# A change to a kernel

A Trainium2 kernel in Tile. Each change is traced through the code before it is run; then its result is given, and at the end why.

## The reference

~~~python
import jax, jax.numpy as jnp
from jax import lax
import numpy as np
D_MODEL = 2048
BATCH = 1
SEQ = 512
DEPTH = 1
DEC_BATCH = 8
DEC_SEQ = 1
PAST_LEN = 4096
PAGE_SIZE = 128
MIX_DIM = D_MODEL
CONV_DIM = MIX_DIM // 2
CONV_GROUPS = 16
CONV_WIDTH = 3
GLA_HEADS = 4
GLA_V_DIM = MIX_DIM - CONV_DIM
GLA_QK_DIM = GLA_V_DIM // 2
GLA_DK = GLA_QK_DIM // GLA_HEADS
GLA_DV = GLA_V_DIM // GLA_HEADS
GATE_RANK = 16
GATE_TAU = 16.0
GLA_CHUNK = 64
D_FF = 5632
EPS = 1e-6
_S1 = CONV_DIM
_S2 = _S1 + CONV_DIM
_S3 = _S2 + CONV_DIM
_S4 = _S3 + GLA_QK_DIM
_S5 = _S4 + GLA_QK_DIM
_S6 = _S5 + GLA_V_DIM
_S7 = _S6 + GLA_V_DIM
IN_COLS = _S7 + GATE_RANK
kernel_name = "hybrid_shortconv_gla_convffn_step"
def rmsnorm(x, g):
    xf = x.astype(jnp.float32)
    var = jnp.mean(xf * xf, axis=-1, keepdims=True)
    return (xf * lax.rsqrt(var + EPS) * g.astype(jnp.float32)).astype(x.dtype)
def causal_dwconv(u, prev, w):
    full = jnp.concatenate([prev.astype(u.dtype), u], axis=1)
    L = u.shape[1]
    y = full[:, 0:L] * w[0]
    for tap in range(1, CONV_WIDTH):
        y = y + full[:, tap:tap + L] * w[tap]
    return y, full[:, -(CONV_WIDTH - 1):]
def pick_chunk(L):
    return GLA_CHUNK if L % GLA_CHUNK == 0 else L
def gla_chunked(q, k, v, logf, s0, chunk):
    B, L, H, DK = q.shape
    DV = v.shape[-1]
    n = L // chunk
    def blocks(t):
        return jnp.moveaxis(t.reshape((B, n, chunk) + t.shape[2:]), 1, 0)
    mask = jnp.tril(jnp.ones((chunk, chunk), dtype=bool))[None, :, :, None, None]
    def step(S, inp):
        qc, kc, vc, gc = inp
        b = jnp.cumsum(gc, axis=1)
        inter = jnp.einsum('bihk,bhkv->bihv', qc * jnp.exp(b), S)
        diff = b[:, :, None] - b[:, None, :]
        decay = jnp.exp(jnp.where(mask, diff, -jnp.inf))
        A = jnp.einsum('bihk,bjhk,bijhk->bhij', qc, kc, decay)
        intra = jnp.einsum('bhij,bjhv->bihv', A, vc)
        bC = b[:, -1]
        kdec = kc * jnp.exp(bC[:, None] - b)
        S_new = jnp.exp(bC)[..., None] * S + jnp.einsum('bjhk,bjhv->bhkv', kdec, vc)
        return S_new, inter + intra
    s_fin, o = lax.scan(step, s0, (blocks(q), blocks(k), blocks(v), blocks(logf)))
    o = jnp.moveaxis(o, 0, 1).reshape(B, L, H, DV)
    return o, s_fin
def mixer(xn, conv_prev, gla_prev, w_in, conv_w, gate_w2, gate_b, gla_norm_g, w_out, chunk):
    Bn, L, _ = xn.shape
    proj = xn @ w_in
    bg, cg, hin, q, k, v, og, glr = jnp.split(proj, [_S1, _S2, _S3, _S4, _S5, _S6, _S7], axis=-1)
    cu, conv_new = causal_dwconv(cg * hin, conv_prev, conv_w)
    ya = bg * cu
    f32 = jnp.float32
    logf = jax.nn.log_sigmoid((glr @ gate_w2 + gate_b).astype(f32)) / GATE_TAU
    qh = q.astype(f32).reshape(Bn, L, GLA_HEADS, GLA_DK) * (GLA_DK ** -0.5)
    kh = k.astype(f32).reshape(Bn, L, GLA_HEADS, GLA_DK)
    vh = v.astype(f32).reshape(Bn, L, GLA_HEADS, GLA_DV)
    lf = logf.reshape(Bn, L, GLA_HEADS, GLA_DK)
    o, s_new = gla_chunked(qh, kh, vh, lf, gla_prev.astype(f32), chunk)
    var = jnp.mean(o * o, axis=-1, keepdims=True)
    o = o * lax.rsqrt(var + EPS) * gla_norm_g.astype(f32).reshape(GLA_HEADS, GLA_DV)
    yb = (o.reshape(Bn, L, GLA_V_DIM) * jax.nn.silu(og.astype(f32))).astype(xn.dtype)
    out = jnp.concatenate([ya, yb], axis=-1) @ w_out
    return out, conv_new, s_new
def conv_ffn(xn, prev, w_up, conv_w, conv_b, w_down):
    u, v = jnp.split(xn @ w_up, 2, axis=-1)
    cu, new = causal_dwconv(u, prev, conv_w)
    h = jax.nn.silu(cu + conv_b) * v
    return h @ w_down, new
def trunk(x, conv_prev, gla_prev, ffn_prev, norm_mix_g, w_in, conv_w, gate_w2, gate_b,
          gla_norm_g, w_out, norm_ffn_g, w_up, ffn_conv_w, ffn_conv_b, w_down, final_norm_g):
    chunk = pick_chunk(x.shape[1])
    convs, glas, ffns = [], [], []
    for l in range(DEPTH):
        m, c_new, s_new = mixer(rmsnorm(x, norm_mix_g[l]), conv_prev[l], gla_prev[l], w_in[l],
                                conv_w[l], gate_w2[l], gate_b[l], gla_norm_g[l], w_out[l], chunk)
        x = x + m
        f, f_new = conv_ffn(rmsnorm(x, norm_ffn_g[l]), ffn_prev[l], w_up[l], ffn_conv_w[l],
                            ffn_conv_b[l], w_down[l])
        x = x + f
        convs.append(c_new)
        glas.append(s_new)
        ffns.append(f_new)
    return rmsnorm(x, final_norm_g), jnp.stack(convs), jnp.stack(glas), jnp.stack(ffns)
def setup_inputs(seed: int = 0) -> dict:
    key = jax.random.key(seed)
    ks = jax.random.split(key, 20)
    nrm = jax.random.normal
    f32 = jnp.float32
    return {
        "x_prompt": nrm(ks[0], (BATCH, SEQ, D_MODEL), f32),
        "x_sample": nrm(ks[1], (DEC_BATCH, DEC_SEQ, D_MODEL), f32),
        "state_conv": nrm(ks[2], (DEPTH, DEC_BATCH, CONV_WIDTH - 1, CONV_DIM), f32),
        "state_gla": 0.5 * nrm(ks[3], (DEPTH, DEC_BATCH, GLA_HEADS, GLA_DK, GLA_DV), f32),
        "state_ffn_conv": nrm(ks[4], (DEPTH, DEC_BATCH, CONV_WIDTH - 1, D_FF), f32),
        "norm_mix_g": 1.0 + 0.02 * nrm(ks[5], (DEPTH, D_MODEL), f32),
        "w_in": nrm(ks[6], (DEPTH, D_MODEL, IN_COLS), f32) * D_MODEL ** -0.5,
        "conv_w": nrm(ks[7], (DEPTH, CONV_WIDTH, CONV_DIM), f32) * CONV_WIDTH ** -0.5,
        "gate_w2": nrm(ks[8], (DEPTH, GATE_RANK, GLA_QK_DIM), f32) * GATE_RANK ** -0.5,
        "gate_b": 0.1 * nrm(ks[9], (DEPTH, GLA_QK_DIM), f32),
        "gla_norm_g": 1.0 + 0.02 * nrm(ks[10], (DEPTH, GLA_V_DIM), f32),
        "w_out": nrm(ks[11], (DEPTH, MIX_DIM, D_MODEL), f32) * MIX_DIM ** -0.5,
        "norm_ffn_g": 1.0 + 0.02 * nrm(ks[12], (DEPTH, D_MODEL), f32),
        "w_up": nrm(ks[13], (DEPTH, D_MODEL, 2 * D_FF), f32) * D_MODEL ** -0.5,
        "ffn_conv_w": nrm(ks[14], (DEPTH, CONV_WIDTH, D_FF), f32) * CONV_WIDTH ** -0.5,
        "ffn_conv_b": 0.02 * nrm(ks[15], (DEPTH, D_FF), f32),
        "w_down": nrm(ks[16], (DEPTH, D_FF, D_MODEL), f32) * D_FF ** -0.5,
        "final_norm_g": 1.0 + 0.02 * nrm(ks[17], (D_MODEL,), f32),
    }
def reference(x_prompt, x_sample, state_conv, state_gla, state_ffn_conv, norm_mix_g, w_in,
              conv_w, gate_w2, gate_b, gla_norm_g, w_out, norm_ffn_g, w_up, ffn_conv_w,
              ffn_conv_b, w_down, final_norm_g):
    dt = x_prompt.dtype
    zero_conv = jnp.zeros((DEPTH, BATCH, CONV_WIDTH - 1, CONV_DIM), dt)
    zero_gla = jnp.zeros((DEPTH, BATCH, GLA_HEADS, GLA_DK, GLA_DV), jnp.float32)
    zero_ffn = jnp.zeros((DEPTH, BATCH, CONV_WIDTH - 1, D_FF), dt)
    y_prompt, conv_p, gla_p, ffn_p = trunk(
        x_prompt, zero_conv, zero_gla, zero_ffn, norm_mix_g, w_in, conv_w, gate_w2, gate_b,
        gla_norm_g, w_out, norm_ffn_g, w_up, ffn_conv_w, ffn_conv_b, w_down, final_norm_g)
    y_sample, conv_s, gla_s, ffn_s = trunk(
        x_sample, state_conv, state_gla, state_ffn_conv, norm_mix_g, w_in, conv_w, gate_w2,
        gate_b, gla_norm_g, w_out, norm_ffn_g, w_up, ffn_conv_w, ffn_conv_b, w_down, final_norm_g)
    return (y_prompt, y_sample, conv_p, gla_p, ffn_p, conv_s, gla_s, ffn_s)
_drawn_inputs = setup_inputs
def setup_inputs(seed=0):
    import zlib
    import numpy as np
    out = dict(_drawn_inputs(seed))
    spreads = {}
    factors = {'gla_norm_g': 8.0, 'norm_ffn_g': 2.92, 'ffn_conv_b': 6.702, 'final_norm_g': 2.827}
    for name, (base, spread) in spreads.items():
        noise = np.random.default_rng([zlib.crc32(name.encode()), seed]).standard_normal(out[name].shape)
        drawn = base * np.exp(spread * noise) if base else spread * noise
        out[name] = __import__('jax').numpy.asarray(drawn.astype(out[name].dtype))
    for name, factor in factors.items():
        out[name] = (out[name] * factor).astype(out[name].dtype)
    return out
~~~

## The kernel

This version passes the check below. Parts that the changes do not touch are left out, as marked.

~~~python
from collections import deque
from contextlib import ExitStack
import concourse.bass as bass
import concourse.tile as tile
from concourse import mybir
from concourse.masks import make_identity
from concourse._compat import with_exitstack
F32 = mybir.dt.float32
F32R = mybir.dt.float32r
U8 = mybir.dt.uint8
AF = mybir.ActivationFunctionType
ALU = mybir.AluOpType
PSUM = bass.MemoryType.PSUM
DRAM = bass.MemoryType.DRAM
P = 128
D = 2048
KD = D // P
NP = 512
NS = 8
T = NP + NS
HT = T // 2
# ... lines 22 to 24 left out
FF = 5632
NF = FF // P
# ... lines 27 to 38 left out
):
# ... lines 40 to 42 left out
    w_in, w_out, w_up, w_down = w_in[0], w_out[0], w_up[0], w_down[0]
    cp = ctx.enter_context(tc.tile_pool(name="consts", bufs=1))
    wp = ctx.enter_context(tc.tile_pool(name="weights", bufs=3))
    tp = ctx.enter_context(tc.tile_pool(name="tmp", bufs=8))
    dp = ctx.enter_context(tc.tile_pool(name="scratch", bufs=1, space=DRAM))
# ... lines 48 to 71 left out
    def tmp():
        return tp.tile([P, T + 2], F32, tag="t", name="t")
    def two(ap):
        return ap.rearrange("p (a b) -> p a b", a=2)
# ... lines 76 to 94 left out
    def split(src, hi, lo, scale=None):
        if scale is None:
            nc.scalar.activation(hi, src, AF.Copy)
            nc.vector.tensor_tensor(lo, src, hi.bitcast(F32), op=ALU.subtract)
        else:
            nc.scalar.activation(hi, src, AF.Copy, scale=scale)
            nc.vector.scalar_tensor_tensor(
                lo, src, scale, hi.bitcast(F32), op0=ALU.mult, op1=ALU.subtract
            )
    def halves(t):
        return t[:, :HT], t[:, HT:T]
    def mm3(outs, lhs, acts, first, last):
        wh, wl = lhs
        xh, xl = acts
# ... lines 109 to 115 stand in the diff
            return
        while queue:
            try:
                next(queue[0])
                return
            except StopIteration:
                queue.popleft()
    def drain():
        while soon or queue:
            tick()
    def new_mm():
        return [mmp.tile([P, 512], F32, tag="mm", name="mm") for _ in range(2)]
    def span(ps, w, acts, k0, pk0, nk, nkt):
        outs = [x[:, :HT] for x in ps]
        for k in range(k0, k0 + nk):
            mm3(outs, (w[0][:, k - pk0, :], w[1][:, k - pk0, :]), acts[k], k == 0, k == nkt - 1)
    def group(w, c0, acts):
        ps = new_mm()
        ws = [piece(w, k0, 8, c0, P) for k0 in (0, 8)]
# ... lines 135 to 140 stand in the diff
    ones = cp.tile([P, P], F32, name="ones")
    nc.vector.memset(ones, 1.0)
    eps_t = cp.tile([P, 1], F32, name="eps_t")
    nc.vector.memset(eps_t, EPS)
    actx = ctx.enter_context(ExitStack())
    bigA = actx.enter_context(tc.tile_pool(name="bigA", bufs=1, side="right"))
    bctx = ctx.enter_context(ExitStack())
    b12p = bctx.enter_context(tc.tile_pool(name="b12", bufs=1))
    def pair_tiles(pool, tag):
        return [pool.tile([P, T], F32R, tag=f"{tag[0]}{s}{tag[1:]}", name=tag[0] + s) for s in "hl"]
    xa, xw = [], {}
    for k in range(KD):
        if k < KD // 2:
            if k % 2 == 0:
                b11 = pair_tiles(bigA, f"b{k // 2}")
                b12 = pair_tiles(b12p, f"c{k // 2}")
            xa.append([(halves(x)[k % 2], halves(y)[k % 2]) for x, y in zip(b11, b12)])
        else:
            xw[0, k], xw[1, k] = pair_tiles(bigA, f"x{k}")
            xa.append([halves(xw[i, k]) for i in range(2)])
    xT_d = dp.tile([KD, P, T], F32, name="xT_d")
    x1_d = dp.tile([KD, P, T], F32, name="x1_d")
# ... lines 163 to 168 stand in the diff
    stc = cp.tile([P, 8, 16], F32, name="stc")
    stf = cp.tile([P, NF, 16], F32, name="stf")
    R = cp.tile([P, T], F32, name="R")
    glr = cp.tile([P, T], F32, tag="glr", name="glr")[:32, :]
    gmix, gffn, gb, gng, cw = (
        par[:, 0:16], par[:, 16:32], par[:, 32:36], par[:, 36:44], par[:, 44:68]
    )
    fcw, fcb = parf[:, 0 : 3 * NF], parf[:, 3 * NF : 4 * NF]
    def ptt(out, a, b, op):
        nc.gpsimd.tensor_tensor(out, a, b, op=op)
    def newton(r, v, t, eng):
        eng.tensor_tensor(t, r, r, op=ALU.mult)
        eng.tensor_tensor(t, t, v, op=ALU.mult)
        eng.tensor_scalar(t, t, -0.5, 1.5, op0=ALU.mult, op1=ALU.add)
        eng.tensor_tensor(r, r, t, op=ALU.mult)
    def rsqrt(src, n, v, r, t, eng):
        nc.scalar.activation(v, src, AF.Identity, scale=1.0 / n, bias=eps_t)
        nc.scalar.activation(r, v, AF.Ln)
        nc.scalar.activation(r, r, AF.Exp, scale=-0.5)
# ... lines 188 to 403 left out
    def bank():
# ... lines 405 to 408 left out
    def conv_tap(c, z, w, taps, j, bias=None):
        tap = w[:, 2 * taps + j : 2 * taps + j + 1]
# ... lines 411 to 414 left out
    def conv_rest(c, z, w, taps, j, st):
        tap = lambda i: w[:, i * taps + j : i * taps + j + 1]
        for i in (1, 0):
            nc.vector.scalar_tensor_tensor(
                c[:, :NP], z[:, i : i + NP], tap(i), c[:, :NP], op0=ALU.mult, op1=ALU.add
            )
            nc.vector.scalar_tensor_tensor(
                c[:, NP:T], st[:, i::2], tap(i), c[:, NP:T], op0=ALU.mult, op1=ALU.add
            )
# ... lines 424 to 442 left out
        nc.scalar.activation(out, out, AF.Exp, scale=-0.5)
# ... lines 444 to 446 left out
        for _ in rsqrt_rest(rsqrt_sums(src), n, out):
            pass
    zp = actx.enter_context(tc.tile_pool(name="zpads", bufs=1, side="right"))
    yt1 = actx.enter_context(tc.tile_pool(name="yt1", bufs=1, side="right"))
# ... lines 451 to 455 left out
    def next_z():
        zcount[0] += 1
        return zpad[zcount[0] % 2]
    def keep_last(z, j, n, new_p, new_s, get=None):
        jj = j % n
        if jj == 0:
            last[0] = zp.tile([P, 10, n], F32, tag=f"last{n}", name="last", bufs=2)
        if get:
            nc.scalar.activation(last[0][:, :, jj], z[:, NP:], AF.Copy)
        else:
            nc.gpsimd.tensor_copy(last[0][:, :, jj], z[:, NP:])
        if jj == n - 1:
            lt, c0 = last[0], (j - n + 1) * P
            def out():
                ps = (get or bank)()
                nc.tensor.transpose(
                    ps[: 10 * n, :P], lt.rearrange("p r j -> p (r j)"), idn
                )
                flat = zp.tile([110, P], F32, tag="flat", name="flat", bufs=2)
                nc.scalar.activation(flat[: 10 * n, :], ps[: 10 * n, :P], AF.Copy)
                for r in range(10):
                    dst = new_p[0, 0, r] if r < 2 else new_s[0, r - 2, 1]
                    (nc.gpsimd if get else nc.sync).dma_start(
                        dst[c0 : c0 + n * P].rearrange("(j p) -> j p", p=P),
                        flat[r * n : (r + 1) * n, :],
                    )
            soon.append(lambda: None)
            soon.append(out)
    def minus(out, ps, x):
        nc.vector.scalar_tensor_tensor(out, ps, -1.0, x, op0=ALU.mult, op1=ALU.subtract)
    def add(out, x, y):
        nc.vector.tensor_tensor(out, x, y, op=ALU.add)
    def sub(out, x, y):
        nc.vector.tensor_tensor(out, x, y, op=ALU.subtract)
# ... lines 490 to 492 left out
    slots = [None] * KD
    forms_d, xd = {"wo": g_d}, {}
    def load_form(kind, c, j):
        home = (7 * c + j) % 8
        parts_ = []
        for x in range(2):
            tiles = []
            for q in range(2):
                t = slots[2 * home + q].tile(
                    [P, T], F32R, tag=f"y{'hl'[x]}{2 * home + q}", name="form"
                )
                first = kind == "wo" or c == 0 and x == 1
                (nc.gpsimd if first else nc.sync).dma_start(
                    two(t.bitcast(F32)),
                    forms_d[kind][c][PLACE[ORDER[j]], x, 2 * q : 2 * q + 2].rearrange(
                        "i p c -> p i c"
                    ),
                )
                tiles += halves(t)
            parts_.append(tiles)
        xd[kind, c, ORDER[j]] = list(zip(*parts_))
    def stored(src, dst, hi):
        hi = hi[:, : src.shape[1]]
        split(src, hi.bitcast(F32R), src.bitcast(F32R))
        for d, x in zip(dst, (hi, src)):
            if len(d.shape) == 3:
# ... lines 519 to 524 stand in the diff
        sub(t1, b11, b12)
        minus(t2, t1, b22)
        sub(t3, b22, b12)
# ... lines 528 to 540 stand in the diff
        def mixed_done(k, y):
            if k % 2 == 0:
                return
            he, dst, i = even.pop(k - 1), g_d[k // 8], k // 2 % 4
            t21, t34 = pair_sums(he, y)
            for src, f in ((halves(he)[0], 6), (t21, 0), (t34, 2), (y, 4)):
                n = 1 if f == 6 else 2
                stored(src, [dst[f : f + n, x, i] for x in range(2)], tmp())
        def conv_tile(j):
            ps = group(w_in, 1024 + j * P, xa)
            cgr = tmp()
            evac(ps, cgr[:, :T])
            ps = group(w_in, 2048 + j * P, xa)
            hr = tmp()
            evac(ps, hr[:, :T])
            z = next_z()
            ptt(z[:, 2:], cgr[:, :T], hr[:, :T], ALU.mult)
            keep_last(z, j, 8, new_conv_p, new_conv_s)
            c = conv(z, cw, 8, j, stc[:, j, :])
            ps = group(w_in, j * P, xa)
            bgr, ya = tmp(), mixed(j)
            evac(ps, bgr[:, :T])
# ... lines 563 to 569 stand in the diff
            nc.gpsimd.memset(qm, 0.0)
            sel = gp.tile([P, NS], F32, name="sel")
            nc.gpsimd.memset(sel, 0.0)
            for j in range(4):
                nc.gpsimd.affine_select(
                    out=sel, in_=sel, compare_op=ALU.not_equal, fill=1.0,
                    base=-32 * j, pattern=[[-1, NS]], channel_multiplier=1,
                )
            w2s = gp.tile([32, 512], F32, name="w2s")
# ... lines 579 to 581 left out
            def v_rows(v, vt, d, c0, n):
                pb = bank()
# ... lines 584 to 598 left out
            def gla_head(h, q, k, vt):
# ... lines 600 to 780 left out
                sq, sq2, ro = tmp(), tmp(), tmp()
                nc.scalar.activation(sq[:, :T], o[:, 0, :], AF.Square)
                nc.scalar.activation(sq2[:, :T], o[:, 1, :], AF.Square)
                ptt(sq[:, :T], sq[:, :T], sq2[:, :T], ALU.add)
                yield
                rsqrt_wide(sq[:, :T], DV, ro[:, :T])
                yield
                yield
                for d in range(2):
                    nc.vector.scalar_tensor_tensor(
                        o[:, d, :], o[:, d, :], gng[:, 2 * h + d : 2 * h + d + 1], ro[:, :T],
                        op0=ALU.mult, op1=ALU.mult,
                    )
# ... lines 794 to 799 stand in the diff
                ps = group(w_in, 3072 + h * P, xa) if h else first[1]
                assert done[0] >= h - 1
                q = gp.tile([P, T], F32, tag="qk", name="q", bufs=5)
                for o, p, rr in zip(halves(q), ps, halves(R)):
                    nc.vector.scalar_tensor_tensor(
                        o, p[:, :HT], QSCALE, rr, op0=ALU.mult, op1=ALU.mult
                    )
                vt = gp.tile([P, 4, DV], F32, tag="vt", name="vt", bufs=2)
                v = []
                for d in range(2):
                    ps = group(w_in, 4096 + h * DV + d * P, xa)
                    t = gp.tile([P, T], F32, tag="v", name="v", bufs=2)
                    evac(ps, t)
                    v.append(t)
                    soon.append(lambda t=t, vt=vt, d=d: v_rows(t, vt, d, 0, 4))
                soon.append(lambda v=v, h=h: v_samples(v, h))
                queue.append(gla_head(h, q, k, vt))
# ... lines 817 to 829 stand in the diff
            evac(ps, og[:, :T])
# ... lines 831 to 857 stand in the diff
    def weights(source, dma7):
        raw, s = {}, wxp.tile([P, 1024], F32, tag="s", name="s", bufs=1)
        loads = []
        for m, k in ((1, 1), (2, 1), (2, 2), (1, 2)):
            w = (wp if m == 1 else wxr).tile(
                [P, 1024], F32, tag="raw", name="raw", bufs=m + 2
            )
            src = source(m, k)
            loads.append((w.rearrange("p (k c) -> p k c", k=src.shape[1]), src))
            raw[m, k] = w
        for x in loads[:3]:
            nc.sync.dma_start(*x)
        def plus(out, x, y):
            return lambda: nc.vector.tensor_tensor(out, x, y, op=ALU.add)
        def dma_plus(out, x):
            return lambda: nc.gpsimd.dma_start(out, x, accum_op=ALU.add)
        src = {
            1: raw[1, 1], 2: raw[1, 2], 3: s, 4: raw[2, 2], 5: s, 6: s, 7: raw[2, 1],
        }
        sums = {
            5: plus(s, raw[2, 2], raw[2, 1]), 6: plus(s, s, raw[1, 1]), 3: plus(s, s, raw[1, 2]),
        }
        if not dma7:
            sums[7] = plus(raw[2, 1], raw[2, 1], raw[1, 1])
        return dict(
# ... lines 883 to 898 stand in the diff
        def sum_next():
            if i + 1 < len(order):
                kind, at, r = order[i + 1]
                if r in state[kind, at]["sums"]:
                    state[kind, at]["sums"][r]()
        if i >= len(order):
            return
        in_place = i + 1 < len(order) and order[i + 1][2] == 6
        kind, at, r = order[i]
        src = state[kind, at]["src"][r]
        his[i] = wp.tile([P, 1024], F32R, tag="hi", name="hi")
        nc.scalar.activation(his[i], src, AF.Copy)
        if not in_place:
            sum_next()
        los[i] = wp.tile([P, 1024], F32R, tag="lo", name="lo")
        nc.vector.tensor_tensor(los[i], src, his[i].bitcast(F32), op=ALU.subtract)
# ... lines 915 to 921 stand in the diff
        kind, at, r = order[i]
        st = state[kind, at]
        b = BANK[r]
        if b not in st["bank"]:
            st["bank"][b] = mm_bank()[:, :HT]
        wh, wl = (x.rearrange("p (k c) -> p k c", k=8) for x in (his.pop(i), los.pop(i)))
        for k in range(8):
            xh, xl = xq[INPUT[r], k]
            for j, (w, x) in enumerate(((wh, xh), (wh, xl), (wl, xh))):
                nc.tensor.matmul(
                    st["bank"][b], w[:, k, :], x, start=b not in st["used"] and k == 0 and j == 0,
                    stop=k == 7 and j == 2, skip_group_check=True,
                )
        st["used"].add(b)
    def copied(st, b):
        st["bank"][b] = bank()[:, :HT]
        st["used"].add(b)
        nc.scalar.activation(st["bank"][b], st["bank"]["a"], AF.Copy)
    def up_finish(i):
        kind, (t,), r = order[i]
        st = state[kind, (t,)]
        bk = st["bank"]
# ... lines 944 to 948 left out
        elif r == 5:
            st["c"] = tmp()[:, :HT]
            nc.scalar.activation(st["c"], bk["c"], AF.Copy)
        elif r == 7:
            st["v"] = tmp()
            add(st["v"][:, HT:T], bk["a"], st["c"])
        elif r == 4:
            nc.scalar.activation(st["v"][:, :HT], bk["a"], AF.Copy)
        z1, z2 = st["z"][:, 2 : 2 + HT], st["z"][:, 2 + HT : 2 + T]
        if r == 2 and t < 2:
            nc.scalar.activation(z1, bk["e"], AF.Copy)
        elif r == 2:
            nc.vector.tensor_tensor(z1, bk["e"], R[:, :HT], op=ALU.mult)
        elif r == 3:
# ... lines 963 to 968 stand in the diff
        d = 0 if t else 5
        yield d
        x = z[:, 2 : 2 + T] if t < 2 else v[:, :T]
        nc.vector.tensor_tensor(x, x, R, op=ALU.mult)
        yield d + 0.5
        c = tmp()
        conv_tap(c, z, fcw, NF, t, fcb[:, t : t + 1])
        conv_rest(c, z, fcw, NF, t, stf[:, t, :])
        yield d + 1.5
        s = tmp()
        nc.scalar.activation(s[:, :T], c[:, :T], AF.Silu)
        keep_last(
            z, t, 11, new_ffn_p, new_ffn_s,
            lambda: seeded["f"][:, :512] if t == NF - 1 else mm_bank(),
        )
        if t < 2:
            yield d + 3
            nc.vector.tensor_tensor(v[:, :T], v[:, :T], R, op=ALU.mult)
        yield d + 3.5
        h = tmp()[:, :T]
        nc.vector.scalar_tensor_tensor(h, v[:, :T], -1.0, s[:, :T], op0=ALU.mult, op1=ALU.mult)
        if t >= NF - CH:
            yield d + 4.5
            stored(h, hl_d[t - NF + CH], fh())
            return
        if t % 2 == 0:
            even[t] = h
            return
        he, dst = even.pop(t - 1), f_d[t // 8]
        i = t // 2 % 4
        yield 7
        t21, t34 = pair_sums(he, h)
        yield 8.5
        stored(halves(he)[0], [dst[6, x, i] for x in range(2)], fh())
        yield 10.5
        stored(t21, [dst[0:2, x, i] for x in range(2)], fh())
        yield 11.5
        stored(t34, [dst[2:4, x, i] for x in range(2)], tmp())
        yield 14
        stored(h, [dst[4:6, x, i] for x in range(2)], fh())
    def fh():
        return wxp.tile([P, T], F32, tag="fh", name="fh")
    f_d = [dp.tile([7, 2, 4, P, HT], F32, name=f"f_d{c}") for c in range(NCD)]
    forms_d["down"] = f_d
    hl_d = [[dp.tile([P, T], F32, name=f"h{s}_d{t}") for s in "hl"] for t in range(CH)]
    even = {}
    def two_banks(name):
# ... lines 1016 to 1026 stand in the diff
    def load_residual(g):
        new_sums(g)
        for q in range(4):
            nc.gpsimd.dma_start(two(acc[g, q]), rows_of(xT_d, "wo", g, q))
    def add_residual(g):
        for q in range(4):
            nc.gpsimd.dma_start(
                two(acc[g, q]), rows_of(x1_d, "down", g, q), accum_op=ALU.add
            )
    def load_last():
        for i in range(CH):
            ts = pair_tiles(bigA, f"b{i}")
            for t, d in zip(ts, hl_d[i]):
# ... lines 1040 to 1045 left out
    def chunk_product(i):
        kind, (c, g), r = order[i]
        st = state[kind, (c, g)]
# ... lines 1049 to 1063 left out
    def chunk_finish(i):
        kind, (c, g), r = order[i]
        st = state[kind, (c, g)]
        bk = st["bank"]
        def onto(q, b, op=ALU.add):
            a = two(acc[g, q])
            if kind == "down" and c == 0 and (q, b) not in ((1, "f"), (3, "a")):
                scale = 1.0 if op == ALU.add else -1.0
                nc.scalar.activation(a, inner(bk[b]), AF.Copy, scale=scale)
            else:
                nc.vector.tensor_tensor(a, a, inner(bk[b]), op=op)
        if r in (1, 6):
            b = "e" if r == 1 else "f"
            bk[b] = seeded.pop(b) if b in seeded else two_banks(b)
            st["used"].add(b)
            nc.scalar.activation(inner(bk[b]), inner(bk["a"]), AF.Copy)
        if r == 6:
            onto(1, "c")
            onto(3, "c", ALU.subtract)
        elif r == 2:
            onto(0, "e")
        elif r == 7:
            onto(3, "a", ALU.subtract)
        elif r == 3:
# ... lines 1088 to 1108 stand in the diff
            a, m = acc[g, q], first_tile("wo", g, q // 2)
            kept = a
            if g == NG - 1 and q in (1, 2):
                kept = tmp()[:, :T]
                nc.scalar.activation(kept, a, AF.Copy)
            nc.sync.dma_start(rows_of(x1_d, "wo", g, q), two(kept))
            xg[q] = tmp()[:, :T]
            for j in range(2):
                nc.scalar.activation(
                    halves(xg[q])[j], halves(a)[j], AF.Copy, scale=gffn[:, m + j : m + j + 1]
# ... lines 1119 to 1126 left out
        def out(f, t):
            if f == 7 or g == NG - 1:
                split(t, *form(f, g))
            else:
                hi = tmp()[:, :T]
                split(t, hi.bitcast(F32R), t.bitcast(F32R))
                for d, x in zip((t_d[f - 4, g, 0], t_d[f - 4, g, 1]), (hi, t)):
                    nc.sync.dma_start(d, x)
# ... lines 1135 to 1144 left out
        t1, t2 = xg[0], tmp()[:, :T]
# ... lines 1146 to 1170 left out
    def norm_sums():
        pss = []
        for b in range(2):
            pss.append(bank())
            for j, x in enumerate(halves(ssq[b])):
                nc.tensor.matmul(pss[b][:, :HT], ones, x, start=j == 0, stop=j == 1)
        return pss
    def run_steps(now):
        for s in list(steps):
            while s and s[1] + s[2] <= now:
                s[2] = next(s[0], None)
                if s[2] is None:
                    steps.remove(s)
                    s = None
    def marked(ps, x):
# ... lines 1186 to 1197 stand in the diff
        if j == 0 and more:
            begin(n + 1)
# ... lines 1200 to 1226 stand in the diff
        prepare(i + 2)
        if j == 5 and more:
            state[groups[n + 1]]["seventh"]()
        run_steps(i + 0.5)
        tick()
        if i == NW + 7:
            factors = rsqrt_rest(norm_sums(), D, R)
        if i in (NW + 8, NW + 9):
# ... lines 1235 to 1241 stand in the diff
            if c == 0 and g == NG - 1 and j >= 1:
                load_form("wo", 1, j)
            if c == 1 and g == NG - 1:
                for f, h in {
                    1: ((5, 0), (5, 1)), 2: ((5, 2),), 3: ((4, 0), (4, 1)), 4: ((4, 2),),
# ... lines 1247 to 1263 stand in the diff
                if g == NG - 1 and j >= 1:
                    load_form("down", c + 1, j)
            elif g == 1 and j == 1:
                load_last()
        in_order()
    chunk_finish(len(order) - 1)
    in_order()
    assert not steps and not even
    pctx.close()
    mmp = pctx.enter_context(tc.tile_pool(name="mm", bufs=4, space=PSUM))
    msp = pctx.enter_context(tc.tile_pool(name="misc", bufs=4, space=PSUM))
    yctx.close()
    fp = ctx.enter_context(tc.tile_pool(name="fin", bufs=1, side="right"))
# ... lines 1277 to 1285 left out
    def half(b, tiles):
        t0, n = PARTS[b]
        fin = fp.tile([P, len(tiles), D], F32, name=f"y{b}")
        sums = fp.tile([P, 3, 4], F32, tag="sums", name="sums", bufs=2)
# ... lines 1290 to 1332 left out
        def finish():
# ... lines 1334 to 1339 left out
            for b in range(4):
                for i, (u0, un) in enumerate(tiles):
# ... lines 1342 to 1346 left out
                    dst = y_sample[:, 0, :] if u0 == NP else y_prompt[0, u0 : u0 + un, :]
# ... lines 1348 to 1385 left out
~~~

## The check

Each version is built for the chip and then run in the instruction-level simulator with its race detector on. The run must end, and the outputs must be finite and agree with the reference within bounds. A version can fail by a data race, a semaphore race, a deadlock, NaN or inf, wrong values, a read of memory that it has not written, or a refusal by the build. The simulator fills memory that was never written with NaN and refuses most reads of bytes that still belong to an earlier tile. Tile gives a tile its slot at its first write; tiles of one tag take their slots in the order in which the code first writes them, while other ready work may be reordered; a deadlock over slots is found when the kernel is built. The race detector takes semaphore waits and drains, with what follows from them, as order. Queue order serves between TensorE's matmuls and transposes, except in the row-tile case below; on another engine it does not order a compute instruction's write after an earlier compute instruction's read, whatever the distance. It also counts as data races, when nothing orders them, two engines on one PSUM bank and 32-partition quadrant, reads included; two matmuls from different row tiles of one tiling mode into one bank and quadrant; and two Pool instructions in which different Q7 cores both read or both write the same 16 partitions, the cores being counted from each operand's start partition. A wait on an engine's compute instruction covers its earlier compute instructions. Most reads of SBUF or PSUM bytes last written under another tensor's name are refused, padding included.

## Change 1, to the kernel above

~~~diff
--- before.py
+++ after.py
@@ -109,7 +109,7 @@
         for i, (w, x) in enumerate(((wh, xh), (wh, xl), (wl, xh))):
             for o, xx in zip(outs, x):
                 nc.tensor.matmul(o, w, xx, start=first and i == 0, stop=last and i == 2)
-    soon, queue = deque(), deque()
+    soon, queue, extra = deque(), deque(), deque()
     def tick():
         if soon:
             soon.popleft()()
@@ -135,6 +135,8 @@
         for k0 in range(0, KD, 4):
             span(ps, ws[k0 // 8], acts, k0, k0 // 8 * 8, 4, KD)
             tick()
+        if extra and next(extra[0], extra) is extra:
+            extra.popleft()
         return ps
     idn = cp.tile([P, P], F32, name="idn")
     make_identity(nc, idn)
@@ -163,6 +165,7 @@
     o_d = dp.tile([NH * 2, P, T], F32, name="o_d")
     g_d = [dp.tile([7, 2, 4, P, HT], F32, name=f"g_d{c}") for c in range(2)]
     t_d = dp.tile([3, 4, 2, P, T], F32, name="t_d")
+    mt_d = dp.tile([4, 4, 2, P, T], F32, name="mt_d")
     v_d = dp.tile([NH, NS, DV], F32, name="v_d")
     par = cp.tile([P, 68], F32, name="par")
     parf = cp.tile([P, 176], F32, name="parf")
@@ -519,6 +522,56 @@
                 x = two(x)
                 d = d.rearrange("f p c -> p f c")
             nc.gpsimd.dma_start(d, x)
+    def acc_tag(n):
+        return f"x{'hl'[n % 2]}{8 + n // 2}"
+    xq = {}
+    def form(f, g):
+        if f == 1:
+            x = pair_tiles(bigA, f"b{g}")
+        elif f in (2, 3):
+            x = [
+                bigA.tile([P, T], F32R, tag=acc_tag(4 * g + q), name="b2")
+                for q in ((0, 3) if f == 2 else (1, 2))
+            ]
+        else:
+            k = {5: 0, 4: 4, 6: 8, 7: 12}[f] + g
+            x = [slots[k].tile([P, T], F32R, tag=f"y{s}{k}", name=f"y{s}{k}") for s in "hl"]
+        for j, q in enumerate(zip(*(halves(y) for y in x))):
+            xq[f, 2 * g + j] = q
+        return x
+    def first_tile(kind, g, m):
+        return 4 * g + 2 * m if kind == "down" else 2 * g + 8 * m
+    def rows_of(d, kind, g, q):
+        m, b = first_tile(kind, g, q // 2), q % 2
+        return d[m : m + 2, :, b * HT : (b + 1) * HT].rearrange("m p c -> p m c")
+    def mixer_sums(g):
+        xg = [tmp()[:, :T] for _ in range(4)]
+        for q, x in enumerate(xg):
+            m = first_tile("mix", g, q // 2)
+            nc.gpsimd.dma_start(two(x), rows_of(xT_d, "mix", g, q))
+            for j, h in enumerate(halves(x)):
+                nc.scalar.activation(h, h, AF.Copy, scale=gmix[:, m + j : m + j + 1])
+        def out(f, t):
+            if g == 0:
+                split(t, *form(f, g))
+            else:
+                stored(t, [mt_d[f - 4, g, x] for x in range(2)], tmp())
+        yield
+        t1, t2 = xg[0], tmp()[:, :T]
+        sub(t1, xg[0], xg[1])
+        minus(t2, t1, xg[3])
+        out(5, t1)
+        yield
+        minus(xg[2], t2, xg[2])
+        out(4, t2)
+        out(7, xg[2])
+        yield
+        sub(xg[1], xg[3], xg[1])
+        out(6, xg[1])
+    def load_mixer_sums(g):
+        for f in (5, 4, 7, 6):
+            for x, t in enumerate(form(f, g)):
+                nc.gpsimd.dma_start(t.bitcast(F32), mt_d[f - 4, g, x])
     def pair_sums(he, h):
         t21, t34 = tmp()[:, :T], tmp()[:, :T]
         (b11, b12), (b21, b22), (t2, t1), (t3, t4) = map(halves, (he, h, t21, t34))
@@ -528,13 +581,13 @@
         minus(t4, t2, b21)
         return t21, t34
     with ExitStack() as mix:
-        slots[:4] = [yt1] * 4
-        even = {}
+        slots[0::4] = [yt1] * 4
+        even, evp = {}, [None]
         def mixed(k):
             if k % 2:
                 return tmp()[:, :T]
             if k < KD // 2:
-                even[k] = yt1.tile([P, T], F32, tag="yl3", name="ye")
+                even[k] = evp[0].tile([P, T], F32, tag="ye", name="ye")
             else:
                 even[k] = zpad[0][:, 2 : 2 + T]
             return even[k]
@@ -563,7 +616,7 @@
             nc.vector.tensor_tensor(ya, bgr[:, :T], c[:, :T], op=ALU.mult)
             mixed_done(j, ya)
         with ExitStack() as gl:
-            gp = gl.enter_context(tc.tile_pool(name="gla", bufs=1))
+            gp = evp[0] = gl.enter_context(tc.tile_pool(name="gla", bufs=1))
             at = gp.tile([P, 4, P], F32, name="at")
             nc.gpsimd.memset(at, 0.0)
             qm = gp.tile([P, NS, 32], F32, name="qm")
@@ -794,6 +847,8 @@
                     nc.sync.dma_start(o_d[2 * h + d], o[:, d, :])
                 done[0] += 1
             for h in range(NH):
+                if h == 1:
+                    extra.extend(mixer_sums(g) for g in range(4))
                 ps = group(w_in, 3584 + h * P, xa) if h else first[0]
                 k = gp.tile([P, T], F32, tag="qk", name="k", bufs=5)
                 evac(ps, k)
@@ -817,13 +872,15 @@
                 if h:
                     conv_tile(h - 1)
             conv_tile(NH - 1)
-            assert not queue, len(queue)
+            assert not queue and not extra, (len(queue), len(extra))
         yctx = ctx.enter_context(ExitStack())
-        slots[4:14] = [yctx.enter_context(tc.tile_pool(name="yt2", bufs=1, side="right"))] * 10
+        yt2 = yctx.enter_context(tc.tile_pool(name="yt2", bufs=1, side="right"))
+        slots[1::4] = slots[2::4] = [yt2] * 4
         wxr = yctx.enter_context(tc.tile_pool(name="raw2", bufs=4, side="right"))
-        for j in range(4, 8):
-            conv_tile(j)
-        for j in range(8):
+        wxp = yctx.enter_context(tc.tile_pool(name="sums", bufs=2, side="right"))
+        for g in (1, 2):
+            load_mixer_sums(g)
+        for j in range(2):
             og, e, on = tmp(), mixed(8 + j), tmp()
             nc.sync.dma_start(on[:, :T], o_d[j])
             ps = group(w_in, 5120 + j * P, xa)
@@ -831,27 +888,34 @@
             nc.scalar.activation(e, og[:, :T], AF.Silu)
             nc.vector.tensor_tensor(e, e, on[:, :T], op=ALU.mult)
             mixed_done(8 + j, e)
-            if 2 <= j < 6:
-                for x in range(2 * j - 4, min(2 * j - 2, 7)):
-                    load_form("wo", 0, x)
     bctx.close()
-    wx = ctx.enter_context(ExitStack())
-    wxp = wx.enter_context(tc.tile_pool(name="sums", bufs=2))
-    slots[14:] = [yctx.enter_context(tc.tile_pool(name="yt3", bufs=1, side="right"))] * 2
+    slots[3::4] = [yctx.enter_context(tc.tile_pool(name="yt3", bufs=1))] * 4
+    load_mixer_sums(3)
+    for k in range(8):
+        for f, kk, b in ((1, k, 0), (2, k + 8, 0), (3, k + 8, 1)):
+            xq[f, k] = [xa[kk][x][b] for x in range(2)]
     for dst, src in ((new_conv_s, state_conv), (new_ffn_s, state_ffn_conv)):
         nc.gpsimd.dma_start(dst[0, :, 0, :], src[0, :, 1, :])
     NG = KD // 4
     def up_source(t, m, k):
         c0 = (m - 1) * FF + t * P
         return w_up[(k - 1) * 1024 : k * 1024, c0 : c0 + P].rearrange("(k p) c -> p k c", p=P)
-    def first_tile(kind, g, m):
-        return 2 * g + 8 * m if kind == "wo" else 4 * g + 2 * m
     def chunk_source(kind, w, c, g, m, k):
         c0 = first_tile(kind, g, m - 1) * P
         return w[8 * c * P : 8 * (c + 1) * P, c0 : c0 + 2 * P].rearrange(
             "(i t p) c -> t p i c", t=2, p=P
         )[k - 1]
+    MIX = (
+        ("ch", 4), ("ch", 5), ("b", 4), ("og", 2), ("ch", 6), ("ch", 7), ("b", 6), ("og", 4),
+        ("og", 6),
+    )
+    def mix_source(n, m, k):
+        what, j = MIX[n]
+        c0 = {"ch": 1024 * m + j * P, "b": (j + m - 1) * P, "og": 5120 + (j + m - 1) * P}[what]
+        return w_in[(k - 1) * 1024 : k * 1024, c0 : c0 + P].rearrange("(k p) c -> p k c", p=P)
     def source(kind, at):
+        if kind == "mix":
+            return lambda m, k: mix_source(*at, m, k)
         if kind == "up":
             return lambda m, k: up_source(*at, m, k)
         return lambda m, k: chunk_source(kind, w_out if kind == "wo" else w_down, *at, m, k)
@@ -883,16 +947,20 @@
             src=src, sums=sums, bank={}, used=set(), rest=loads[3],
             seventh=dma_plus(raw[2, 1], raw[1, 1]) if dma7 else lambda: None,
         )
-    groups = [("wo", (c, g)) for c in range(2) for g in range(NG)]
+    groups = [("mix", (n,)) for n in range(len(MIX))]
+    groups += [("wo", (c, g)) for c in range(2) for g in range(NG)]
     groups += [("up", (t,)) for t in range(NF)]
     groups += [("down", (c, g)) for c in range(NCD) for g in range(NG)]
     order = [(*x, r) for x in groups for r in ORDER]
-    NW = 7 * 2 * NG
+    NM = 7 * len(MIX)
+    NW = NM + 7 * 2 * NG
     NU = NW + 7 * NF
     state, his, los = {}, {}, {}
     def begin(n):
         kind, at = groups[n]
-        state[kind, at] = weights(source(kind, at), kind == "up" or at[0] > 0)
+        state[kind, at] = weights(
+            source(kind, at), kind == "up" or kind in ("mix", "wo") and at[0] > 0
+        )
     def load_rest(n):
         nc.sync.dma_start(*state[groups[n]]["rest"])
     def prepare(i):
@@ -915,7 +983,6 @@
         if in_place:
             sum_next()
     BANK = {1: "a", 6: "a", 7: "a", 4: "a", 5: "c", 2: "e", 3: "f"}
-    xq = {}
     def mm_bank():
         return mmp.tile([P, 512], F32, tag="mm", name="mm")
     def up_product(i):
@@ -963,6 +1030,93 @@
             add(z2, bk["f"], st["c"])
             if t >= 2:
                 nc.vector.tensor_tensor(z2, z2, R[:, HT:], op=ALU.mult)
+    R2 = cp.tile([P, T], F32, tag="glr", name="R2")
+    conv_z = {}
+    def mult(out, x, y):
+        nc.vector.tensor_tensor(out, x, y, op=ALU.mult)
+    def mix_finish(i):
+        kind, (n,), r = order[i]
+        st = state[kind, (n,)]
+        bk = st["bank"]
+        what, j = MIX[n]
+        if r == 1:
+            copied(st, "e")
+        elif r == 6:
+            copied(st, "f")
+        elif r == 5:
+            st["c"] = tmp()[:, :HT]
+            nc.scalar.activation(st["c"], bk["c"], AF.Copy)
+        elif r in (2, 7):
+            st[r] = tmp()[:, :T]
+        if r in (2, 3):
+            u = halves(st[2])
+            f = halves(conv_z[j] if what == "b" else R)
+            if r == 3:
+                add(u[1], bk["f"], st["c"])
+                if what != "ch":
+                    mult(u[1], u[1], f[1])
+            elif what == "ch":
+                nc.scalar.activation(u[0], bk["e"], AF.Copy)
+            else:
+                mult(u[0], bk["e"], f[0])
+        elif r in (7, 4):
+            v = halves(st[7])
+            if r == 7:
+                add(v[1], bk["a"], st["c"])
+            if what == "b":
+                f = halves(conv_z[j + 1])
+                if r == 7:
+                    mult(v[1], v[1], f[1])
+                else:
+                    mult(v[0], bk["a"], f[0])
+            elif r == 4:
+                nc.scalar.activation(v[0], bk["a"], AF.Copy)
+    def mix_gate(n):
+        st = state.pop(("mix", (n,)))
+        u, v = st[2], st[7]
+        what, j = MIX[n]
+        if what == "ch":
+            zt = next_z()
+            z = zt[:, 2 : 2 + T]
+            nc.vector.scalar_tensor_tensor(z, u, -1.0, v, op0=ALU.mult, op1=ALU.mult)
+            mult(z, z, R2)
+            yield 1.5
+            c = tmp()
+            tap = cw[:, 16 + j : 17 + j]
+            nc.scalar.activation(c[:, :T], z, AF.Copy, scale=tap)
+            keep_last(zt, j, 8, new_conv_p, new_conv_s, mm_bank)
+            yield 3.5
+            conv_rest(c, zt, cw, 8, j, stc[:, j, :])
+            yield 4.5
+            nc.vector.scalar_tensor_tensor(
+                z, c[:, :T], 1.0 if j % 2 == 0 else -1.0, R, op0=ALU.mult, op1=ALU.mult
+            )
+            conv_z[j] = z
+            return
+        k = j
+        if what == "og":
+            k = 8 + j
+            mult(v, v, R)
+            on = [tmp()[:, :T] for _ in range(2)]
+            for x in range(2):
+                nc.sync.dma_start(on[x], o_d[j + x])
+            yield 0.5
+            nc.scalar.activation(u, u, AF.Silu)
+            nc.scalar.activation(v, v, AF.Silu, scale=-1.0)
+            yield 3
+            mult(u, u, on[0])
+            mult(v, v, on[1])
+            yield 4
+        dst, i = g_d[k // 8], k // 2 % 4
+        t21, t34 = pair_sums(u, v)
+        yield 4.5
+        stored(halves(u)[0], [dst[6:7, x, i] for x in range(2)], fh())
+        yield 7
+        stored(v, [dst[4:6, x, i] for x in range(2)], fh())
+        yield 7.5
+        stored(t21, [dst[0:2, x, i] for x in range(2)], fh())
+        yield 10.5
+        stored(t34, [dst[2:4, x, i] for x in range(2)], fh())
     def gate(t):
         st = state.pop(("up", (t,)))
         z, v = st["z"], st["v"]
@@ -1016,11 +1170,6 @@
         return dnp[0].tile([P, 1024], F32, tag=name, name=name)
     def inner(ps):
         return ps.rearrange("p (m c) -> p m c", m=2)[:, :, :HT]
-    def acc_tag(n):
-        return f"x{'hl'[n % 2]}{8 + n // 2}"
-    def rows_of(d, kind, g, q):
-        m, b = first_tile(kind, g, q // 2), q % 2
-        return d[m : m + 2, :, b * HT : (b + 1) * HT].rearrange("m p c -> p m c")
     def new_sums(g):
         for q in range(4):
             acc[g, q] = bigA.tile([P, T], F32, tag=acc_tag(4 * g + q), name="acc")
@@ -1088,21 +1237,7 @@
             onto(1, "f")
         elif r == 4:
             onto(2, "a", ALU.subtract)
-    ssq = [cp.tile([P, T], F32, tag="glr", name="ssq"), R]
-    def form(f, g):
-        if f == 1:
-            x = pair_tiles(bigA, f"b{g}")
-        elif f in (2, 3):
-            x = [
-                bigA.tile([P, T], F32R, tag=acc_tag(4 * g + q), name="b2")
-                for q in ((0, 3) if f == 2 else (1, 2))
-            ]
-        else:
-            k = {5: 0, 4: 4, 6: 8, 7: 12}[f] + g
-            x = [slots[k].tile([P, T], F32R, tag=f"y{s}{k}", name=f"y{s}{k}") for s in "hl"]
-        for j, q in enumerate(zip(*(halves(y) for y in x))):
-            xq[f, 2 * g + j] = q
-        return x
+    ssq = []
     def projected(g):
         xg = {}
         def ready(q):
@@ -1186,12 +1321,13 @@
         for m in range(2):
             nc.tensor.matmul(inner(ps)[:, m, :], x[:, :P], x, start=True, stop=True)
     in_order = InOrder(nc.gpsimd.engine, nc.sync.engine)
+    mult(R2, R, R)
     begin(0)
     load_rest(0)
-    load_residual(0)
     prepare(0)
     prepare(1)
     steps, seeded = [], {}
+    finish = {"mix": mix_finish, "wo": chunk_finish, "up": up_finish, "down": chunk_finish}
     for i, (kind, at, r) in enumerate(order):
         j, n = i % 7, i // 7
         more = n + 1 < len(groups)
@@ -1200,27 +1336,30 @@
         if j == 2 and more:
             load_rest(n + 1)
         if i:
-            (up_finish if order[i - 1][0] == "up" else chunk_finish)(i - 1)
-        if i in (0, NW, NU):
+            finish[order[i - 1][0]](i - 1)
+        if i in (NM, NW, NU):
             pctx.close()
-        if i in (0, NU):
+        if i in (NM, NU):
             dnp[0] = pctx.enter_context(tc.tile_pool(name="down", bufs=1, space=PSUM))
             seeded = {b: two_banks(b) for b in "ef"}
         elif i == NW:
             mmp = pctx.enter_context(tc.tile_pool(name="mm", bufs=4, space=PSUM))
             msp = pctx.enter_context(tc.tile_pool(name="misc", bufs=4, space=PSUM))
-        (up_product if kind == "up" else chunk_product)(i)
+        (up_product if kind in ("mix", "up") else chunk_product)(i)
         if j == 0:
-            if n and groups[n - 1][0] == "up":
-                steps.append([gate(groups[n - 1][1][0]), i, 0])
+            if n and groups[n - 1][0] in ("mix", "up"):
+                before, (t,) = groups[n - 1]
+                steps.append([(gate if before == "up" else mix_gate)(t), i, 0])
             if kind == "wo" and at[0] == 1:
+                if not ssq:
+                    ssq += [cp.tile([P, T], F32, tag="glr", name="ssq"), R]
                 steps.append([projected(at[1]), i, 0])
         run_steps(i)
-        if i in (0, NU):
+        if i in (NM, NU):
             marked(seeded["e"], xd[kind, 0, 1][0][0])
-        if i in (2, NU + 2):
+        if i in (NM + 2, NU + 2):
             marked(seeded["f"], xd[kind, 0, 1][0][0])
-        if i == NW:
+        if i in (0, NW):
             x = xq[1, 0][0]
             for ps in [bank() for _ in range(4)]:
                 nc.tensor.matmul(ps[:, :HT], x[:, :P], x, start=True, stop=True)
@@ -1235,7 +1374,7 @@
             next(factors)
         if kind == "wo":
             c, g = at
-            if c == 0 and g == 0 and j == 0:
+            if c == 0 and g == 2 and j == 0:
                 load_form("wo", 1, 0)
             if c == 0 and j == 4 and g + 1 < NG:
                 load_residual(g + 1)
@@ -1247,17 +1386,19 @@
                     5: ((6, 0), (6, 1)), 6: ((6, 2),),
                 }.get(j, ()):
                     load_sum(f, h)
-        if kind == "up" and at[0] == NF - 1:
+        if 7 * n in (NM - 7, NU - 7):
             for x in {1: (0, 1), 2: (2, 3), 4: (4, 5), 6: (6,)}.get(j, ()):
-                load_form("down", 0, x)
+                load_form(groups[n + 1][0], 0, x)
+        if i == NM - 1:
+            load_residual(0)
         if kind == "down":
             c, g = at
             if c == 0 and g == 0 and j == 1:
                 drain()
             if c == 0 and j == 0:
                 new_sums(g)
-            if c == 1 and j == 5:
-                add_residual((g + 2) % NG)
+            if j == 5 and (c, g) in ((1, 0), (1, 1), (1, 2), (2, 2)):
+                add_residual({0: 2, 1: 3}.get(g, c - 1))
             if c + 1 < NCD:
                 if g == 1 and j == 1:
                     load_form("down", c + 1, 0)
~~~

### Trace

1. The hunks in order.
- `extra` deque. `group` advances one generator step at its end.
- New DRAM tile `mt_d`.
- `form`, `first_tile`, `rows_of` and `acc_tag` move up. `mixer_sums` and `load_mixer_sums` are new.
- `slots[0::4]` is yt1, `[1::4]` and `[2::4]` are yt2, `[3::4]` is yt3, now on the left side. `ye` moves to the gla pool.
- `wxp` moves to the right side under `yctx`. Only conv tiles 0..3 and og tiles 0, 1 stay direct.
- Nine "mix" groups are put before "wo", with `NM` = 63, `R2`, `mix_finish` and `mix_gate`.
- `dma7` is off for "down". `ssq` is allocated late. Pool switches, marks, `load_form`, `load_residual` and `add_residual` are retimed.

2. Are the sums algebraically right? `projected` is partly left out, but `pair_sums` gives t2 = -t1 - b22 and t4 = -t2 - b21. `mixer_sums` has xg[0..3] = b11, b12, b21, b22. Form 5 is b11-b12, form 4 is t2, form 7 is t4 and form 6 is b22-b12. `stored` overwrites its source with the low part. `out(5, t1)` comes after t2 is formed, `out(4, t2)` after xg[2], and xg[3] is never stored. No destroyed value is read later.

3. Direct operands: `xq[1,k]` is xa[k] token half 0, while `xq[2,k]` and `xq[3,k]` are xa[k+8] halves 0 and 1. `first_tile("mix", g, m)` is 2g+8m and `form` indexes 2g+j, so K rows 0..7 pair with 8..15, as `mix_source` slices by 1024. B12 is not among them, so closing b12 loses nothing. `load_mixer_sums(3)` fills yt3 in the space that b12 leaves, with Tile ordering it after the last reads.

4. Signs. `gate` uses v times -1.0, so the second output is negative and the first positive.
- "ch": z = u·(-1)·v, times R2 = R·R. Both factors lack R, so this is right.
- "b": u is scaled by conv_z[j]. v = -b is scaled by conv_z[j+1], which carries -1.0 for odd j. Both come out positive, with R once.
- "og": u is times R in `mix_finish`. v is times R in the gate, then Silu with scale=-1.0.
- The tap `16 + j` is conv_tap's `2 * taps + j` with taps 8.

5. Is conv_z[5] there when b4 reads it? ORDER is left out. The raw[2,1] DMA sum at j==5 comes right after `prepare(i+2)`, so 5 must be second. 6 follows in place, and `marked(seeded["f"])` at +2 agrees. Slots 8..11 hold form 6, which by `load_form` at j==4 must have been used. The ch5 gate starts at i=14 and sets conv_z[5] at 18.5. If product 7 is at position 4, its finish is at i=19, after that; position 3 would finish at 18 and fail. The branches of `chunk_finish` (1, 6, 2, 7, 3, 4) suggest position 4, but the line itself is unseen.

6. g_d[0] before its loads. b6 is group 6 and its gate starts at 49. Stores fall at 53.5 (place 6), 56 (4:6), 56.5 (0:2) and 59.5 (2:4). Loads are x=0,1 at 57, x=2,3 at 58, x=4,5 at 60 and x=6 at 62. With 2 at position 3, the t34 places are read at 60 and later. For g_d[1], the og6 gate starts at 63 and ends at 73.5. `load_form("wo", 1, 0)` sits at c 0, g 2: i = 63+14 = 77. That closes, and the old g==0 would not have. The pieces all exist: k = 0..6 gives i 0..3, and k = 8..14 gives i 0..3.

7. Slot reuse against the last mix group (56..62). Homes 0,1 are form 5, used at 57 and reloaded after that product. Homes 2,3 are form 4, used at 58. Home 6 is form 7, at 62. `load_residual(0)` at i=62 takes tags x8 and x9, whose readers 2 and 3 are before it. No reload waits on a later product.

8. Does the accumulation onto ACT-written PSUM work? `copied` puts P1 in `bank()` and later matmuls use start=False. The Trainium skill (PSUM) says an engine write leaves has_written alone and a matmul adds only where the bit is set. The mark `if i in (0, NW)` runs a start=True matmul over :HT in four `bank()` tiles, before `finish` at i=1. `keep_last` uses `mm_bank`, so no misc bank loses its bits. The first misc pool's bufs are in left-out lines.

9. The pools close at i == NM, after `finish[...]` of 62. The ch7 transpose began from 43.5 and is long done. Seeds e and f are marked at NM and NM+2, ahead of their copies.

10. Tag glr has one slot. glr was last read in the gla part, then R2 is written by `mult(R2, R, R)` and last read in the ch7 gate at 42. ssq comes at c==1, i ≥ 91. R, as ssq[1], is likewise overwritten only after og6 read it at 63.

11. zpads: conv 0..3 use counts 1..4, ch4 takes zpad[1], ch5 takes zpad[0], ch6 takes zpad[1] at 35 and ch7 zpad[0] at 42. b4 finished reading by 21. even[8] in zpad[0] is consumed before ch5 writes it at 14. Columns 0:2 are untouched. Stats copies at 1.5 precede the overwrite at 4.5, which Tile orders.

12. Tmp slots, eight. At i=63: v, t21 and t34 of og4, u and v of og6, two `on`, giving 7. At 54: v, t21, t34, c, st2, st7, giving 6. In the gla part, `mixer_sums` holds 4 or 5: g=1 runs over conv_tile(0), with cgr, xg×4, ro, t2 and a hi at most 8, where hi frees by its own DMA. `extra` needs 16 calls and 24 groups follow h==1, so the assert holds. Temporaries of `gla_head` in left-out lines could raise this; the count shown closes.

13. Space. yt2 loses 4 tiles: -8320 B. `wxp` adds s 4096 + fh 4160 = 8256 B. The right side falls by 64 B beside b12. Later yt3 (16640 B) equals b12. The gla pool gains `ye`, 2080 B, against an unseen total. Right pools close in stack order and yt3 is alone at the left top.

14. Remaining places. `add_residual` runs for 2, 3, 0 at c=1 and 1 at (2,2), once each, between that group's updates. Down's sum 7 is now a Vector add, after sum 5 read raw[2,1]. `dst[6:7, x, i]` has the shape that `mixed_done` already stored. `wx` is gone, and no printed line names it.

15. Weighing: no printed line yields a fault. The riskiest access is the `load_form("wo", 0, x)` read of g_d[0] just after b6's late stores, closed by x=4,5 loading at 60 after 59.5. What remains is slot pressure or space in the gla part, in unseen lines. The forecast is a pass.

Verdict before the run: it passes the check (chance of passing: 77 in 100).

### Result

The version passed the check. It also gave the right result on a Trainium2 chip.

## Why change 1 passed

A near version produced NaN or inf:

~~~text
NonfiniteError: g_d1_120 has 33280 nan elements, 50%
~~~

From that version to this one:

~~~diff
--- before.py
+++ after.py
@@ -1375,5 +1375,5 @@
         if kind == "wo":
             c, g = at
-            if c == 0 and g == 0 and j == 0:
+            if c == 0 and g == 2 and j == 0:
                 load_form("wo", 1, 0)
             if c == 0 and j == 4 and g + 1 < NG:
~~~

`g_d[1]` was complete before the product loop in the old kernel. This change makes its last pieces inside the loop. The final mix group, `("og", 6)`, has k = 14, so it writes index i = 3 of every place. Its gate starts at `NM` = 63, and its stores are issued at 67.5, 70, 70.5 and 73.5.

The near version issued `load_form("wo", 1, 0)` at g == 0, j == 0, which is step 63. That load is traced before the stores, so Tile has no earlier write to make it wait for. For q = 1 it reads indices 2 and 3, which is 2·128·260 = 66560 elements. The message reports 33280 NaN, 50%, in `g_d1_120`: exactly one index. Index 2, from `("og", 4)`, was already stored for the place read. The missing half is therefore index 3.

With `g == 2` the load is issued at 63 + 14 = 77, after 73.5. The other c = 1 loads start at step 85. The rule comes from the code's issue order together with the check's NaN fill.

The trace in hindsight. The forecast was right. Step 6 decided it: gate start 63, last store 73.5, load at 77, and the remark that the old g==0 would not have closed. The near run confirms that remark. Step 15 ranked the `g_d[0]` loads as riskiest; the near version broke on `g_d[1]`, which step 6 had covered.

Steps 5, 6 and 7 rested on the unprinted `ORDER`, `PLACE` and `INPUT`, and step 8 on unseen bufs. Steps 12 and 13 rested on unseen temporaries and an unseen gla total. The pass settles these doubts for the check: conv_z[5] is ready, the `g_d[0]` places are written in time, and slots and space suffice.

To carry over. When producers of a DRAM scratch tile move into a staged loop, compute the loop step of the last store for each index and place. Compare it with the step that issues the first prefetch of that slice, since a load issued earlier reads unwritten bytes.
